# A change to a kernel

A Trainium2 kernel in raw Bass for eight cores. Each change is traced through the code before it is run; then its result is given, and at the end why.

## The inputs

From the reference program:

~~~python
D_MODEL = 1024
BATCH = 4
SEQ = 4096
DEPTH = 1
GRID_W = 64
NA_HEADS = 8
NA_HEAD_DIM = 64
NA_WIDTH = NA_HEADS * NA_HEAD_DIM
NA_WIN_ROWS = 8
NA_WIN_COLS = 16
F_GROUPS = 4
F_GROUP_DIM = 128
F_WIDTH = F_GROUPS * F_GROUP_DIM
MEM_TOKENS = 256
MEM_HEADS = 4
MEM_HEAD_DIM = 128
MEM_WIDTH = MEM_HEADS * MEM_HEAD_DIM
N_BRANCHES = 3
D_FF = 4 * D_MODEL
IN_WIDTH = 3 * NA_WIDTH + F_WIDTH + MEM_WIDTH + N_BRANCHES * D_MODEL
EPS = 1e-6
NEG_INF = -1e30
def setup_inputs(seed: int = 0) -> dict:
    key = jax.random.key(seed)
    ks = jax.random.split(key, 20)
    f32 = jnp.float32
    def w(k, shape, fan_in):
        return jax.random.normal(k, shape, f32) * (fan_in ** -0.5)
    def gain(k, n):
        return 1.0 + 0.02 * jax.random.normal(k, (n,), f32)
    return {
        "x": jax.random.normal(ks[0], (BATCH, SEQ, D_MODEL), f32),
        "mem": jax.random.normal(ks[1], (BATCH, MEM_TOKENS, D_MODEL), f32),
        "norm1_g": gain(ks[2], D_MODEL),
        "w_in": w(ks[3], (D_MODEL, IN_WIDTH), D_MODEL),
        "b_gate": 0.01 * jax.random.normal(ks[4], (N_BRANCHES * D_MODEL,), f32),
        "na_q_g": gain(ks[5], NA_HEAD_DIM),
        "na_k_g": gain(ks[6], NA_HEAD_DIM),
        "na_rpb": 0.1 * jax.random.normal(ks[7], (NA_HEADS, 2 * NA_WIN_ROWS - 1, 2 * NA_WIN_COLS - 1), f32),
        "w_na_o": w(ks[8], (NA_WIDTH, D_MODEL), NA_WIDTH),
        "w_f": w(ks[9], (F_WIDTH, D_MODEL), F_WIDTH),
        "mem_norm_g": gain(ks[10], D_MODEL),
        "w_mem_kv": w(ks[11], (D_MODEL, 2 * MEM_WIDTH), D_MODEL),
        "mem_q_g": gain(ks[12], MEM_HEAD_DIM),
        "mem_k_g": gain(ks[13], MEM_HEAD_DIM),
        "w_mem_o": w(ks[14], (MEM_WIDTH, D_MODEL), MEM_WIDTH),
        "w_out": w(ks[15], (D_MODEL, D_MODEL), D_MODEL),
        "norm2_g": gain(ks[16], D_MODEL),
        "w_ff1": w(ks[17], (D_MODEL, D_FF), D_MODEL),
        "w_ff2": w(ks[18], (D_FF, D_MODEL), D_FF),
    }
~~~

## The kernel

This version passes the check below. Parts that the changes do not touch are left out, as marked.

~~~python
from contextlib import ExitStack
import numpy as np
import ml_dtypes
import concourse.bass as bass
import concourse.mybir as mybir
from concourse.bass_utils import run_bass_kernel_spmd
F32 = mybir.dt.float32
BF16 = mybir.dt.bfloat16
AF = mybir.ActivationFunctionType
ALU = mybir.AluOpType
EPS = 1e-6
NEG = -1e30
D = 1024
SEQ = 4096
NOWN = 2048
NFR = 18
NA_NCH = 13
def na_band(tl):
    if tl < 2:
        return 0, 4, 4 * tl
    return tl - 2, 5, 8
V_G1, V_G2, V_GM, V_BG, V_QG, V_KG, V_MQG, V_MKG = 0, 8, 16, 24, 48, 49, 50, 51
NVEC = 64
NBLK = 17
MEM_BLK = 5
def _mixed(*lists):
    return [it for its in zip(*lists) for it in its]
def _tb(kind, tb):
    return [(kind, tb, hp) for hp in range(4)]
def _vt(t0, n=4):
    return [("v", t, 0) for t in range(t0, t0 + n)]
ITEMS = (_vt(0) + _tb("k", 0) + _tb("q", 0) + _mixed(_vt(4), _tb("k", 1), _tb("q", 1))
         + [("mk", 0, 0), ("mv", 0, 0), ("mk", 0, 2), ("mv", 1, 0)] + _mixed(_vt(8), _tb("k", 2), _tb("q", 2))
         + _mixed(_tb("q", 3)[:3], _tb("k", 3)[:3], _vt(12, 3)) + [("q", 3, 3), ("k", 3, 3), ("k", 4, 0), ("v", 15, 0), ("k", 4, 2)]
         + _vt(16, 2))
NORMED = [i for i, it in enumerate(ITEMS) if it[0] in ("k", "q", "mk")]
UNIT = {i: u for u, i in enumerate(NORMED)}
NU1 = len(NORMED)
LAST_MEM = ITEMS.index(("mv", 1, 0))
LAST_Q = ITEMS.index(("q", 3, 3))
SLOTS = [("f", i) for i in range(30)] + [("q", 0), ("f", 30), ("q", 1), ("f", 31)]
SUMS_AFTER = {0: 1, 5: 2, 9: 3, 13: 4, 17: 5, 21: 6, 24: 7, 26: 8, 28: 9, 31: 10, 34: 11, 37: 12, 40: 13, 43: 14, 46: 15, 49: 16}
SQ_AFTER = {3: 2, 7: 3, 10: 4, **{i: n + 1 for i, n in SUMS_AFTER.items() if 4 <= n < NBLK - 1}}
CAST_AFTER = {1: 1, 6: 2}
WU_AFTER, QZ_AFTER = (34, 41), 53
def h_block(n):
    return n if n < MEM_BLK else n - 1
def is_pair(it):
    return it[0] == "mk" or (it[0] == "k" and it[1] == 4)
BIAS_AT = len(ITEMS) - 4
def blocks_needed(it):
    kind, a, b = it
    if kind in ("mk", "mv"):
        return MEM_BLK + 1
    last = a // 2 if kind == "v" else min(2 * a + 1, 8)
    return (last if last < MEM_BLK else last + 1) + 1
SB = [0]
for _n in range(64):
    SB.append(SB[-1] + (na_band(_n % 16)[1] + 1) // 2)
SCORE_BANKS, OUT_BANKS = (0, 1, 2, 7), (3, 4)
H0, H1 = slice(0, 64), slice(64, 128)
HT_OFF = 0
R1_OFF = 32768
KT_OFF, VA_OFF, QT_OFF = R1_OFF, R1_OFF + 9216, R1_OFF + 18576
KM_OFF, VM_OFF = R1_OFF + 26768, R1_OFF + 27792
W0 = R1_OFF + 28816
ARENA = W0 + 43008
def build():
    nc = bass.Bass("TRN2", target_bir_lowering=False)
    def dram(n, s, d, kind="ExternalInput"):
        return nc.dram_tensor(n, s, d, kind=kind).ap()
    xt_d = dram("xT", [16, 128, 2048], F32)
    memt_d = dram("memT", [128, 2048], F32)
    wqkv_d = dram("w_qkv", [3, 128, 8, 512], F32)
    wu_d = dram("w_u", [128, 8, 512], F32)
    wmq_d = dram("w_mq", [128, 8, 512], F32)
    wg_d = dram("w_gate", [8, 128, 4096], F32)
# ... lines 78 to 82 left out
    vecs_d = dram("vecs", [128, NVEC], F32)
    nab_d = dram("nabias", [4, 128, 2 * NA_NCH, 128], F32)
    tab_d = dram("ftab", [128, 32, 128], BF16)
    cst_d = dram("consts", [128, 4, 128], BF16)
    cwf_d = dram("wftab", [128, 11, 128], BF16)
    xsc_d = dram("xscratch", [64, 2, 32, 512], BF16, kind="Internal")
    y = dram("y", [4, 128, 8, 512], F32, kind="ExternalOutput")
    def wview(w):
        return w.rearrange("(k p) c -> p k c", p=128)
    st = ExitStack()
    with st:
        def sb(n, s, d):
            return st.enter_context(nc.sbuf_tensor(n, s, d))
        def sem(n):
            return st.enter_context(nc.semaphore(n))
        ar = sb("arena", [128, ARENA], BF16)
        def reg(off, n):
            return ar[:, off:off + n]
        def regf(off, n):
            return ar[:, off:off + 2 * n].bitcast(F32)
        cst = sb("cst", [128, 4, 128], BF16)
        vec = sb("vec", [128, NVEC], F32)
# ... lines 105 to 107 left out
        ps = [st.enter_context(nc.psum_tensor("ps%d" % i, [128, 512], F32)) for i in range(8)]
        psb = [p[:].bitcast(BF16) for p in ps]
        ident, blk64, ones, row_dft = cst[:, 0, :], cst[:, 1, :], cst[:, 2, :], cst[:, 3, :]
        HT = reg(HT_OFF, 32768).rearrange("p (k t) -> p k t", k=8)
        KT = reg(KT_OFF, 9216).rearrange("p (h t) -> p h t", h=4)
        Va = reg(VA_OFF, NFR * 520).rearrange("p (f h e) -> p f h e", f=NFR, h=8)
        QT = reg(QT_OFF, 8192).rearrange("p (h t) -> p h t", h=4)
        kmT = reg(KM_OFF, 1024).rearrange("p (h t) -> p h t", h=4)
        vm = reg(VM_OFF, 1024).rearrange("p (c d) -> p c d", c=2)
        xb = [regf(W0 + 4096 * i, 2048) for i in range(3)]
        sq = [reg(W0 + 12288 + 2048 * i, 2048) for i in range(2)]
# ... lines 119 to 123 left out
        wqkv = [reg(W0 + 30720 + 4096 * i, 4096).rearrange("p (k c) -> p k c", k=8) for i in range(3)]
# ... lines 125 to 135 left out
        XT = upper.rearrange("p k (j e) -> p k j e", j=4)
# ... lines 137 to 144 left out
        Z = reg(W0 + 16384, 8192).rearrange("p (m t) -> p m t", m=4)
# ... lines 146 to 150 left out
        cwf = reg(R1_OFF + 16384, 11 * 128).rearrange("p (n c) -> p n c", n=11)
# ... lines 152 to 160 left out
        w2s = [reg(o + 4096, 4096).rearrange("p (k c) -> p k c", k=4) for o in ffw]
        aTs = [upper[:, 4 * i:4 * i + 4, :] for i in range(2)]
        WORDER = ((2, 0), (1, 1), (0, 0))
        wst = [regf(o, 4096).rearrange("p (k c) -> p k c", k=8) for o in (W0 + 22528, QT_OFF)]
        def h_rows(k, r0, n):
            return HT[:, k, r0 * 64:(r0 + n) * 64]
        d_cst = sem("d_cst")
        d_x = [sem("d_x%d" % i) for i in range(3)]
        d_xa = sem("d_xa")
        d_wa, d_wb = [sem("d_wa%d" % i) for i in range(3)], [sem("d_wb%d" % i) for i in range(3)]
        v_cw, a_cw = sem("v_cw"), sem("a_cw")
        d_wkv, d_wu = sem("d_wkv"), sem("d_wu")
        a_warm = sem("a_warm")
        v_vec2, v_one = sem("v_vec2"), sem("v_one")
        a_sq, p_ss, a_ln, a_rs, v_h = sem("a_sq"), sem("p_ss"), sem("a_ln"), sem("a_rs"), sem("v_h")
        p_it, v_it = sem("p_it"), sem("v_it")
# ... lines 177 to 179 left out
        p_s, a_e, v_pm, p_o = sem("p_s"), sem("a_e"), sem("v_pm"), sem("p_o")
# ... lines 181 to 188 left out
        d_wf, d_cwf, p_wf, v_wf = sem("d_wf"), sem("d_cwf"), sem("p_wf"), sem("v_wf")
# ... lines 190 to 196 left out
        FOLD = {0: [(0, 0), (1, 1)], 1: [(2, 2), (3, 3)], 2: [(0, 4), (1, 5), (2, 6), (3, 7)], 3: [(1, 8), (2, 9), (3, 10)]}
        FOLD_FIRST, FOLD_AT = {16: (1,), 18: (5,), 19: (7,)}, {15: (0,), 16: (2,), 17: (3, 4), 18: (6,)}
        FOLD_BANK = (5, 5, 5, 6, 5, 6, 5, 6)
        ZUSE = [(0, 0, "a"), (1, 0, "v"), (2, 64, "v"), (2, 0, "v"), (3, 64, "a")]
        RING = (0, 1, 5, 6, 2, 3, 7, 4)
        def z_bank(q):
            return ps[RING[q % 8]]
        def query_bank(i):
            return ps[i - 2 if i in (2, 3) else 5]
        def score_bank(m, c):
            return ps[(2, 7)[c] if m == 0 else c]
        BR = (0, 2, 1)
        def gate_banks(idx):
            return ps[RING[(2 * idx + 4) % 8]], ps[RING[(2 * idx + 5) % 8]]
        def z_taken(e, q):
            b, i = q // 5, q % 5
            if ZUSE[i][2] == "a":
                e.wait_ge(az, 2 * b + (1 if i == 0 else 2))
            else:
                e.wait_ge(vz, 3 * b + i)
        def sync_prog(e):
            def load_wa(n):
                wi, stage = WORDER[n]
                e.dma_start(out=wst[stage][:, 0:4, :], in_=wqkv_d[wi][:, 0:4, :]).then_inc(d_wa[wi], 16)
            def load_wb(n):
                wi, stage = WORDER[n]
                e.dma_start(out=wst[stage][:, 4:8, :], in_=wqkv_d[wi][:, 4:8, :]).then_inc(d_wb[wi], 16)
            def load_block(n):
                src = memt_d if n == MEM_BLK else xt_d[h_block(n)]
                e.dma_start(out=xb[n % 3], in_=src).then_inc(d_x[n % 3], 16)
            wv, wk, wq = (w for w, _ in WORDER)
            e.dma_start(out=xb[0][:, 0:1024], in_=xt_d[0][:, 0:1024]).then_inc(d_xa, 16)
            e.dma_start(out=xb[0][:, 1024:2048], in_=xt_d[0][:, 1024:2048]).then_inc(d_x[0], 16)
            e.wait_ge(d_xa, 16)
            load_wa(0)
            e.wait_ge(d_x[0], 16)
            load_wb(0)
            e.wait_ge(d_wa[wv], 16)
            load_block(1)
            e.wait_ge(d_wb[wv], 16)
            load_wa(1)
            e.wait_ge(d_x[1], 16)
            load_wb(1)
            e.wait_ge(d_wa[wk], 16)
            load_block(2)
            e.wait_ge(d_wb[wk], 16)
            e.wait_ge(v_cw, 1)
            e.wait_ge(a_cw, 1)
            load_wa(2)
            e.wait_ge(d_x[2], 16)
            load_wb(2)
            e.wait_ge(d_wa[wq], 16)
            for n in range(3, NBLK):
                e.wait_ge(v_h, 8 * (n - 2))
                load_block(n)
            e.wait_ge(p_it, len(ITEMS))
            e.dma_start(out=ftab, in_=tab_d).then_inc(d_tab, 16)
            for i in range(32):
                e.wait_ge(a_x, i + 1)
                for c2 in range(2):
                    e.dma_start(out=xsc_d[i + 32 * c2].rearrange("a j e -> (a j) e"), in_=Xr[i % 4][c2 * 64:(c2 + 1) * 64, :]).then_inc(d_xo[i % 4], 16)
            for s in range(4):
                e.wait_ge(d_xo[s], 32 * 8)
            e.wait_ge(p_u, 32)
            for a in range(2):
                e.dma_start(out=upper[a * 64:(a + 1) * 64], in_=xsc_d[:, a].rearrange("c (k j) e -> c k (j e)", k=8)).then_inc(d_xt, 16)
            e.wait_ge(p_o, 64)
            e.dma_start(out=cwf, in_=cwf_d).then_inc(d_cwf, 16)
            def load_x(tb):
                for h in range(2):
                    e.dma_start(out=x1[tb][:, :, h * 256:(h + 1) * 256], in_=xt_d[2 * tb + h].rearrange("p (k t) -> p k t", k=8)).then_inc(d_xr[tb], 16)
            e.wait_ge(v_mo, 16)
            load_x(0)
# ... lines 270 to 281 left out
        def gpsimd_prog(e):
            def square(i):
                if i == 0:
                    e.wait_ge(v_pm, 48)
                e.wait_ge(m_cp, i + 1)
                if i >= 2:
                    e.wait_ge(m_s, i - 1)
                e.tensor_tensor(out=msq[i % 2], in0=mtq[i % 3], in1=mtq[i % 3], op=ALU.mult).then_inc(m_sq, 1)
            e.wait_ge(v_cw, 3)
            e.wait_ge(a_cw, 3)
            e.dma_start(out=wkv, in_=wview(w_mem_kv)).then_inc(d_wkv, 16)
            e.wait_ge(p_it, LAST_MEM + 1)
            e.dma_start(out=wuf, in_=wu_d[:, 0:4, :]).then_inc(d_wu, 16)
            e.wait_ge(v_wu, 4)
            e.dma_start(out=wuf, in_=wu_d[:, 4:8, :]).then_inc(d_wu, 16)
            e.wait_ge(v_wu, 8)
            e.dma_start(out=nab[0], in_=nab_d[0]).then_inc(d_nab[0], 16)
            e.wait_ge(p_it, LAST_Q + 1)
            e.memset(qzf[0].bitcast(F32), 0.0).then_inc(g_qz, 1)
            e.wait_ge(p_it, len(ITEMS))
            e.memset(qzf[1].bitcast(F32), 0.0).then_inc(g_qz, 1)
            for hp in range(1, 4):
                if hp == 1:
                    e.wait_ge(v_it, len(ITEMS))
                    e.wait_ge(v_h, 8 * NBLK)
                else:
                    e.wait_ge(v_pm, 16 * (hp - 1))
# ... lines 309 to 311 left out
            for i in range(3):
                square(i)
            e.wait_ge(p_o, 64)
            e.dma_start(out=wf, in_=w_f.rearrange("(g p) c -> p g c", p=128)).then_inc(d_wf, 16)
            for dc in range(2):
# ... lines 317 to 336 left out
        def wait_bank_read(e, g):
            grp, i = g // 48, g % 48
            if i < 16:
                e.wait_ge(a_rl, 16 * grp + i + 1)
            else:
                e.wait_ge(v_f2, 32 * grp + i - 16 + 1)
        def ff_bank(g):
            return ps[RING[(g + 6) % 8]]
        def out_bank(w):
            return ps[RING[(4 + w % 6) % 8]]
        def sums_bank(tb):
            return ps[RING[2 + tb % 2]]
        def merged_mul(idx):
            return (idx // 3) * 5 + (1, 2, 4)[idx % 3]
        def tensor_prog(e):
            def token_sums(n):
                out = ps[7][:, (n % 2) * 256:(n % 2) * 256 + 256]
                if n == 0:
                    e.wait_ge(a_sq, 1)
                else:
                    e.wait_ge(a_sq, n + 2)
                if n >= 1:
                    e.wait_ge(a_ln, n)
                for k in range(8):
                    if n == 0 and k == 4:
                        e.wait_ge(a_sq, 2)
                    ins = e.matmul(out, lhsT=ones, rhs=sq[n % 2][:, k * 256:(k + 1) * 256], start=(k == 0), stop=(k == 7))
                ins.then_inc(p_ss, 1)
            def head_sums(i):
                u = UNIT[i]
                if u >= 2:
                    e.wait_ge(f_ln, u - 1)
                e.wait_ge(f_sq, u + 1)
                mat = ones if ITEMS[i][0] == "mk" else blk64
                e.matmul(ps[5 + u % 2][:], lhsT=mat, rhs=hsq[u % 2], start=True, stop=True).then_inc(f_s, 1)
            def project(i):
                kind, a, b = it = ITEMS[i]
                out = ps[i % 5][:]
                if i >= 5:
                    e.wait_ge(v_it, i - 4)
                if i > 0:
                    e.wait_ge(v_h, 8 * blocks_needed(it))
                if kind in ("mk", "mv"):
                    e.wait_ge(d_wkv, 16)
                else:
                    n = "vkq".index(kind) + 1
                    e.wait_ge(v_cw, n)
                    if i > 0:
                        e.wait_ge(a_cw, n)
                if is_pair(it):
                    for n in (b, b + 1):
                        half = out[:, (n - b) * 256:(n - b) * 256 + 256]
                        for k in range(8):
                            if kind == "mk":
                                ins = e.matmul(half, lhsT=wkv[:, k, n * 128:(n + 1) * 128], rhs=hm[:, k, :], start=(k == 0), stop=(k == 7))
                            else:
                                ins = e.matmul(half, lhsT=wqkv[1][:, k, n * 128:(n + 1) * 128], rhs=h_rows(k, 32, 4), start=(k == 0), stop=(k == 7))
                    ins.then_inc(p_it, 1)
                    return
                for k in range(8):
                    if i == 0:
                        e.wait_ge(v_h, k + 1)
                        if k == 4:
                            e.wait_ge(a_cw, 1)
                    if kind == "v":
                        ins = e.matmul(out, lhsT=h_rows(k, 2 * a, 2), rhs=wqkv[2][:, k, :], start=(k == 0), stop=(k == 7))
                    elif kind == "mv":
                        ins = e.matmul(out, lhsT=hm[:, k, a * 128:(a + 1) * 128], rhs=wkv[:, k, 512:1024], start=(k == 0), stop=(k == 7))
                    else:
                        w = wqkv["qkv".index(kind)][:, k, b * 128:(b + 1) * 128]
                        ins = e.matmul(out, lhsT=w, rhs=h_rows(k, 8 * a, 8), start=(k == 0), stop=(k == 7))
                ins.then_inc(p_it, 1)
            e.wait_ge(d_cst, 32)
            token_sums(0)
            for i in range(len(ITEMS)):
                project(i)
                if i - 1 in UNIT:
                    head_sums(i - 1)
                if i in SUMS_AFTER:
                    token_sums(SUMS_AFTER[i])
            def slot_in(t, half):
                kind, i = SLOTS[t]
                out = ps[5 + t % 2][:]
# ... lines 420 to 432 left out
                if half == 1:
                    ins.then_inc(p_u if kind == "f" else p_mq, 1)
            def slot_out(t):
                kind, i = SLOTS[t]
                out = ps[5 + t % 2][:]
                if kind == "f":
                    e.wait_ge(v_u, i + 1)
                    e.matmul(out, lhsT=row_dft, rhs=Ur[i % 2], start=True, stop=True).then_inc(p_x, 1)
                else:
                    e.wait_ge(m_sq, i + 1)
                    e.matmul(out, lhsT=ones, rhs=msq[i % 2], start=True, stop=True).then_inc(m_s, 1)
# ... lines 444 to 457 left out
            def outputs(n):
                hp, tl, par = n // 16, n % 16, n % 2
                b0, nb, voff = na_band(tl)
                e.wait_ge(v_pm, n + 1)
                if n >= 2:
                    e.wait_ge(a_ot, n - 1)
                for hh in range(2):
                    for j in range(nb):
                        ins = e.matmul(ps[OUT_BANKS[par]][:, hh * 65:(hh + 1) * 65], lhsT=PTm[n % 3][:, j * 256 + hh * 128:j * 256 + (hh + 1) * 128],
                                       rhs=Va[:, b0 + j, 2 * hp + hh, :], start=(j == 0), stop=(j == nb - 1))
                ins.then_inc(p_o, 1)
            def turn_outputs(n):
                par = n % 2
                e.wait_ge(v_on, n + 1)
                e.transpose(out=psb[OUT_BANKS[par]][:, 512:640], in_=onb[par][:], identity=ident).then_inc(p_ot, 1)
            def query_projection(i):
                h, tb = i // 4, i % 4
                if i in (2, 3):
                    e.wait_ge(a_e, 179 + i)
                elif i == 4:
                    e.wait_ge(m_ln, 2)
                else:
                    e.wait_ge(m_cp, i)
                for k in range(8):
                    ins = e.matmul(query_bank(i)[:], lhsT=wmq[:, k, h * 128:(h + 1) * 128], rhs=h_rows(k, 8 * tb, 8), start=(k == 0), stop=(k == 7))
                ins.then_inc(p_mq, 1)
# ... lines 484 to 616 left out
            def norm_sums(w):
                tb, d = w // 8, w % 8
                if d == 0 and tb >= 2:
                    e.wait_ge(n_ln, tb - 1)
                elif w == 0:
                    e.wait_ge(a_g, 96)
                elif w == 8:
                    e.wait_ge(v_m, 160)
                e.wait_ge(n_sq, w + 1)
                e.matmul(sums_bank(tb)[:], lhsT=ones, rhs=nsq[w % 4], start=(d == 0), stop=(d == 7)).then_inc(n_s, 1)
# ... lines 627 to 672 left out
                    ins.then_inc(p_f2, 1)
        def scalar_prog(e):
            def token_squares(n):
                if n == 0:
                    e.wait_ge(d_xa, 16)
                    e.activation(out=sq[0][:, 0:1024], in_=xb[0][:, 0:1024], func=AF.Square).then_inc(a_sq, 1)
                    e.wait_ge(d_x[0], 16)
                    e.activation(out=sq[0][:, 1024:2048], in_=xb[0][:, 1024:2048], func=AF.Square).then_inc(a_sq, 1)
                    return
                e.wait_ge(d_x[n % 3], 16 * (n // 3 + 1))
                if n >= 2:
                    e.wait_ge(p_ss, n - 1)
                e.activation(out=sq[n % 2], in_=xb[n % 3], func=AF.Square).then_inc(a_sq, 1)
            def token_rstd(n):
                e.wait_ge(p_ss, n + 1)
                if n >= 2:
                    e.wait_ge(v_h, 8 * (n - 1))
                r = rs[n % 2]
                e.activation(out=r, in_=ps[7][:, (n % 2) * 256:(n % 2) * 256 + 256], func=AF.Ln, scale=1.0 / D, bias=EPS).then_inc(a_ln, 1)
                e.wait_ge(a_ln, n + 1)
                e.activation(out=r, in_=r, func=AF.Exp, scale=-0.5).then_inc(a_rs, 1)
            def head_squares(i):
                u = UNIT[i]
                e.wait_ge(p_it, i + 1)
                if u >= 2:
                    e.wait_ge(f_s, u - 1)
                e.activation(out=hsq[u % 2], in_=ps[i % 5][:], func=AF.Square).then_inc(f_sq, 1)
            def head_rstd(i):
                u, t = UNIT[i], tf[UNIT[i] % 2]
                inv = 1.0 / 128 if ITEMS[i][0] == "mk" else 1.0 / 64
                e.wait_ge(f_s, u + 1)
                if u >= 2:
                    e.wait_ge(v_it, NORMED[u - 2] + 1)
                e.activation(out=t, in_=ps[5 + u % 2][:], func=AF.Ln, scale=inv, bias=EPS).then_inc(f_ln, 1)
                e.wait_ge(f_ln, u + 1)
                e.activation(out=t, in_=t, func=AF.Exp, scale=-0.5).then_inc(f_ex, 1)
            def cast_w(n):
                wi, stage = WORDER[n]
                e.wait_ge(d_wb[wi], 16)
                e.activation(out=wqkv[wi][:, 4:8, :], in_=wst[stage][:, 4:8, :], func=AF.Copy).then_inc(a_cw, 1)
            def bias_exp(hp, piece):
                if piece == 0:
                    e.wait_ge(d_nab[hp % 2], 16 * (hp // 2 + 1))
                c = slice(*((0, 7), (7, 14), (14, 20), (20, 26))[piece])
                e.activation(out=nab[hp % 2][:, c, :], in_=nab[hp % 2][:, c, :], func=AF.Exp).then_inc(a_nab, 1)
            e.dma_start(out=cst[:], in_=cst_d).then_inc(d_cst, 16)
            e.dma_start(out=vec[:], in_=vecs_d).then_inc(d_cst, 16)
            e.wait_ge(v_one, 1)
            e.activation(out=vec2[:, 3:4], in_=vec2[:, 2:3], func=AF.Square).then_inc(a_warm, 1)
            token_squares(0)
            token_rstd(0)
            cast_w(0)
            token_squares(1)
            for i in range(len(ITEMS)):
# ... lines 727 to 729 left out
                    head_rstd(i - 1)
                if i in SUMS_AFTER:
                    token_rstd(SUMS_AFTER[i])
                if i in CAST_AFTER:
                    cast_w(CAST_AFTER[i])
                if i in SQ_AFTER:
                    token_squares(SQ_AFTER[i])
                if i >= BIAS_AT:
                    bias_exp(0, i - BIAS_AT)
            def query_ln(u):
                t1 = mtf[u % 2]
                if u >= 2:
                    e.wait_ge(v_mq, u - 1)
                e.wait_ge(m_s, u + 1)
                e.activation(out=t1, in_=ps[5 if u < 2 else 6][:], func=AF.Ln, scale=1.0 / 128, bias=EPS).then_inc(m_ln, 1)
            def query_rstd(u):
                t1 = mtf[u % 2]
                e.wait_ge(m_ln, u + 1)
                e.activation(out=t1, in_=t1, func=AF.Exp, scale=-0.5).then_inc(m_ex, 1)
            for s in range(68):
                if s == 62:
                    query_ln(0)
                if s >= 4:
                    n = s - 4
                    hp, tl, par = n // 16, n % 16, n % 2
                    e.wait_ge(p_ot, n + 1)
                    e.activation(out=oT[:, hp, tl * 128:(tl + 1) * 128], in_=psb[OUT_BANKS[par]][:, 512:640], func=AF.Copy).then_inc(a_ot, 1)
                if s < 64:
                    n, tl, par = s, s % 16, s % 2
# ... lines 759 to 761 left out
                    for bi in range((nb + 1) // 2):
                        use = SB[n] + bi
                        ncol = min(512, (nb - 2 * bi) * 256)
                        e.wait_ge(p_s, use + 1)
                        e.activation(out=PTr[par][:, bi * 512:bi * 512 + ncol], in_=ps[SCORE_BANKS[use % 4]][:, 0:ncol], func=AF.Exp).then_inc(a_e, 1)
                if s == 62:
                    query_rstd(0)
# ... lines 769 to 771 left out
                if s % 2 == 1 and s // 2 < 34 and SLOTS[s // 2][0] == "f":
                    i = SLOTS[s // 2][1]
                    e.wait_ge(p_x, i + 1)
                    if i >= 4:
                        e.wait_ge(d_xo[i % 4], 32 * (i // 4))
                    e.activation(out=Xr[i % 4], in_=ps[5 + s // 2 % 2][:], func=AF.Copy).then_inc(a_x, 1)
                if s // 16 < 3 and s % 16 >= 12:
                    bias_exp(s // 16 + 1, s % 16 - 12)
            for i in range(3, 21):
                if i < 19:
# ... lines 782 to 786 left out
                    for c in range(2):
                        e.wait_ge(p_ms, 2 * m + c + 1)
                        e.activation(out=pt[(2 * m + c) % 4], in_=score_bank(m, c)[:], func=AF.Exp).then_inc(a_me, 1)
                if i >= 5:
                    m = i - 5
# ... lines 792 to 817 left out
            def norm_rstd(tb):
                r = nrs[tb % 2]
                if tb >= 2:
                    e.wait_ge(v_ht, 8 * (tb - 1))
                e.wait_ge(n_s, 8 * tb + 8)
                e.activation(out=r, in_=sums_bank(tb)[:], func=AF.Ln, scale=1.0 / D, bias=EPS).then_inc(n_ln, 1)
                e.wait_ge(n_ln, tb + 1)
                e.activation(out=r, in_=r, func=AF.Exp, scale=-0.5).then_inc(n_rs, 1)
# ... lines 826 to 861 left out
        def vector_prog(e):
            def token_scale(n):
                e.wait_ge(a_rs, n + 1)
                gcol = V_GM if n == MEM_BLK else V_G1
                b = h_block(n)
                for k in range(8):
                    dst = hm[:, k, :] if n == MEM_BLK else HT[:, k, 256 * b:256 * b + 256]
                    e.scalar_tensor_tensor(out=dst, in0=xb[n % 3][:, k * 256:(k + 1) * 256], scalar=vec[:, gcol + k:gcol + k + 1],
                                           in1=rs[n % 2], op0=ALU.mult, op1=ALU.mult).then_inc(v_h, 1)
            def take(i):
                kind, a, b = it = ITEMS[i]
                src = ps[i % 5][:]
                if kind == "v":
                    e.wait_ge(p_it, i + 1)
                    e.tensor_copy(out=Va[:, a, :, 0:64], in_=src.rearrange("p (h d) -> p h d", h=8)).then_inc(v_it, 1)
                    return
                if kind == "mv":
                    e.wait_ge(p_it, i + 1)
                    e.tensor_copy(out=vm[:, a, :], in_=src).then_inc(v_it, 1)
                    return
# ... lines 882 to 894 left out
                if it == ("q", 0, 0):
                    e.wait_ge(v_cw, 2)
                    e.wait_ge(a_cw, 2)
                e.scalar_tensor_tensor(out=dst, in0=src, scalar=gain, in1=t, op0=ALU.mult, op1=ALU.mult).then_inc(v_it, 1)
            e.memset(vec2[:, 2:3], 1.0).then_inc(v_one, 1)
            e.memset(Va[:, :, :, 64:65], 1.0).then_inc(v_one, 1)
            e.wait_ge(d_cst, 32)
            e.tensor_scalar(out=vec2[:, 0:1], in0=vec[:, V_QG:V_QG + 1], scalar1=0.125, scalar2=None, op0=ALU.mult).then_inc(v_vec2, 1)
            e.tensor_scalar(out=vec2[:, 1:2], in0=vec[:, V_MQG:V_MQG + 1], scalar1=float(128 ** -0.5), scalar2=None, op0=ALU.mult).then_inc(v_vec2, 1)
            e.wait_ge(v_vec2, 2)
            e.wait_ge(v_one, 2)
            def fold_wu(half):
                e.wait_ge(d_wu, 16 * (half + 1))
                w = wu[:, 4 * half:4 * half + 4, :]
                A, B = wuf[:, :, 0:256], wuf[:, :, 256:512]
                A4, B4 = A.rearrange("p k (g i) -> p k g i", g=4), B.rearrange("p k (g i) -> p k g i", g=4)
                e.tensor_tensor(out=w[:, :, 0:256], in0=A, in1=B, op=ALU.add).then_inc(v_wu, 1)
                e.tensor_tensor(out=w[:, :, 260:512].rearrange("p k (g i) -> p k g i", g=4), in0=A4[:, :, :, 1:64], in1=B4[:, :, :, 1:64], op=ALU.subtract).then_inc(v_wu, 1)
                e.wait_ge(v_wu, 4 * half + 1)
                e.tensor_copy(out=w[:, :, 0:256:64], in_=A[:, :, 0:256:64]).then_inc(v_wu, 1)
                e.tensor_copy(out=w[:, :, 256:260], in_=B[:, :, 0:256:64]).then_inc(v_wu, 1)
            def copy_queries(hp):
                for hh, pr in enumerate((H0, H1)):
                    e.tensor_copy(out=qzz[hp % 2][pr, :, hh, :], in_=QT[pr, hp, :].rearrange("p (t q) -> p t q", t=16)).then_inc(v_qz, 1)
            def cast_w(n):
                wi, stage = WORDER[n]
                e.wait_ge(d_wa[wi], 16)
                e.tensor_copy(out=wqkv[wi][:, 0:4, :], in_=wst[stage][:, 0:4, :]).then_inc(v_cw, 1)
            cast_w(0)
            token_scale(0)
            for i in range(len(ITEMS)):
# ... lines 926 to 939 left out
            def copy_mem_queries(i, bank):
                e.wait_ge(p_mq, i + 1)
                if i >= 3:
                    e.wait_ge(m_sq, i - 2)
                    e.wait_ge(v_mq, i - 2)
                e.tensor_copy(out=mtq[i % 3], in_=bank[:]).then_inc(m_cp, 1)
            def scale_mem_queries(u):
                e.wait_ge(m_ex, u + 1)
                if u >= 2:
                    e.wait_ge(p_ms, 2 * (u - 1))
                e.wait_ge(m_cp, u + 1)
                e.scalar_tensor_tensor(out=mqb[u % 2], in0=mtq[u % 3], scalar=vec2[:, 1:2], in1=mtf[u % 2], op0=ALU.mult, op1=ALU.mult).then_inc(v_mq, 1)
            for s in range(67):
# ... lines 953 to 960 left out
                if s >= 3:
                    n = s - 3
                    par = n % 2
                    pov = ps[OUT_BANKS[par]][:, 0:130].rearrange("p (h e) -> p h e", h=2)
                    e.wait_ge(p_o, n + 1)
                    e.reciprocal(out=rc[:, 2 * par:2 * par + 2], in_=pov[:, :, 64]).then_inc(v_r, 1)
                    if n >= 2:
# ... lines 968 to 992 left out
            def store_wf(q):
                m, half = q // 2, q % 2
                e.wait_ge(p_wf, q + 1)
                e.tensor_copy(out=Wf2[:, m, half * 512:(half + 1) * 512], in_=ps[FOLD_BANK[q]][:]).then_inc(v_wf, 1)
# ... lines 997 to 1036 left out
            def normed(tb, d):
                e.wait_ge(n_rs, tb + 1)
                e.scalar_tensor_tensor(out=h2T[:, d, tb * 512:(tb + 1) * 512], in0=x1[tb][:, d, :], scalar=vec[:, V_G2 + d:V_G2 + d + 1],
                                       in1=nrs[tb % 2], op0=ALU.mult, op1=ALU.mult).then_inc(v_ht, 1)
# ... lines 1041 to 1061 left out
            def _(e):
                tensor_prog(e)
            @block.scalar
            def _(e):
                scalar_prog(e)
            @block.vector
            def _(e):
                vector_prog(e)
            @block.gpsimd
            def _(e):
                gpsimd_prog(e)
            @block.sync
            def _(e):
                sync_prog(e)
    return nc
def _grid_rows(hf):
    r = np.arange(64)
    return r if hf == 0 else 63 - r
# ... lines 1080 to 1099 left out
def _bf16(a):
    return np.ascontiguousarray(a.astype(np.float32)).astype(ml_dtypes.bfloat16)
def _row_dft(hf):
    out = np.zeros((64, 2, 2, 2, 32))
    r, j = _grid_rows(hf)[:, None], np.arange(32)[None, :]
    ang = 2.0 * np.pi * ((r * j) % 64) / 64.0
    im = -np.sin(ang)
    im[:, 0] = np.where(r[:, 0] % 2 == 0, 1.0, -1.0)
    for c in range(2):
        out[:, c, c, 0] = np.cos(ang)
        out[:, c, c, 1] = im
    return out.reshape(128, 128)
# ... lines 1112 to 1127 left out
def _fold_tables():
    m = np.arange(128)
    nrm = 1.0 / np.sqrt(4096.0 * 128.0)
    full = np.zeros((4, 128, 512))
    for g in range(4):
        for i in range(64):
            full[g, :, g * 64 + i] = np.cos(2.0 * np.pi * ((m * i) % 128) / 128.0) * nrm
        full[g, :, 256 + g] = np.where(m % 2 == 0, 1.0, -1.0) * nrm
        for i in range(1, 64):
            full[g, :, 260 + g * 63 + i - 1] = np.sin(2.0 * np.pi * ((m * i) % 128) / 128.0) * nrm
    pick = [(0, 0), (1, 0), (2, 1), (3, 1), (0, 2), (1, 2), (2, 2), (3, 2), (1, 3), (2, 3), (3, 3)]
    return _bf16(np.stack([full[g][:, c * 128:(c + 1) * 128] for g, c in pick], axis=1))
def _consts(hf):
    c = np.zeros((128, 4, 128))
    c[:, 0] = np.eye(128)
    c[:64, 1, :64] = 1.0
    c[64:, 1, 64:] = 1.0
    c[:, 2] = 1.0
    c[:, 3] = _row_dft(hf)
    return _bf16(c)
def _vecs(norm1_g, norm2_g, mem_norm_g, b_gate, na_q_g, na_k_g, mem_q_g, mem_k_g):
    v = np.zeros((128, NVEC), np.float32)
    v[:, V_G1:V_G1 + 8] = np.asarray(norm1_g, np.float32).reshape(8, 128).T
    v[:, V_G2:V_G2 + 8] = np.asarray(norm2_g, np.float32).reshape(8, 128).T
    v[:, V_GM:V_GM + 8] = np.asarray(mem_norm_g, np.float32).reshape(8, 128).T
    v[:, V_BG:V_BG + 24] = np.asarray(b_gate, np.float32).reshape(24, 128).T
    v[:, V_QG] = np.tile(np.asarray(na_q_g, np.float32), 2)
    v[:, V_KG] = np.tile(np.asarray(na_k_g, np.float32), 2)
    v[:, V_MQG] = np.asarray(mem_q_g, np.float32)
    v[:, V_MKG] = np.asarray(mem_k_g, np.float32)
    return v
def _chunks(w):
    return np.ascontiguousarray(w.reshape(-1, 128, w.shape[1]).transpose(1, 0, 2))
def make_in_maps(x, mem, norm1_g, w_in, b_gate, na_q_g, na_k_g, na_rpb, w_na_o, w_f,
                 mem_norm_g, w_mem_kv, mem_q_g, mem_k_g, w_mem_o, w_out, norm2_g, w_ff1, w_ff2):
    f = lambda a: np.ascontiguousarray(np.asarray(a, np.float32))
    x, mem, w_in, w_ff1, w_ff2 = f(x), f(mem), f(w_in), f(w_ff1), f(w_ff2)
    i = np.arange(64)
    cols = np.concatenate([g * 128 + i for g in range(4)] + [g * 128 + np.where(i == 0, 64, 128 - i) for g in range(4)])
# ... lines 1167 to 1170 left out
        gates = [_chunks(w_in[:, 2560 + br * 1024:2560 + (br + 1) * 1024])[:, :, sl].reshape(128, 1024) for br in range(3)]
        w_gate[dc] = np.concatenate(gates + [na_o[:, :, sl].reshape(128, 512), mem_o[:, :, sl].reshape(128, 512)], axis=1)
    shared = {
        "w_qkv": np.stack([_chunks(w_in[:, 512 * n:512 * (n + 1)]) for n in range(3)]),
        "w_u": _chunks(w_in[:, 1536:2048][:, cols]),
        "w_mq": _chunks(w_in[:, 2048:2560]),
        "w_gate": w_gate,
# ... lines 1178 to 1193 left out
_NC_CACHE = {}
def kernel(**inputs):
    maps = make_in_maps(**inputs)
    if "nc" not in _NC_CACHE:
        _NC_CACHE["nc"] = build()
    nc = _NC_CACHE["nc"]
    res = run_bass_kernel_spmd(nc, maps, core_ids=list(range(8)))
    out = np.zeros((4, SEQ, D), np.float32)
    for c in range(8):
        b, hf = c // 2, c % 2
        own = np.asarray(res.results[c]["y"]).transpose(0, 3, 2, 1).reshape(32, 64, D)
        out[b].reshape(64, 64, D)[_grid_rows(hf)[:32]] = own
    return out
~~~

## The check

Each version is built for the chip and then run in the instruction-level simulator with its race detector on. The run must end, and the outputs must be finite and agree with the reference within bounds. A version can fail by a data race, a semaphore race, a deadlock, NaN or inf, wrong values, a read of memory that it has not written, or a refusal by the build. The simulator fills memory that was never written with NaN and refuses most reads of bytes that still belong to an earlier tile.

## Change 1, to the kernel above

~~~diff
--- before.py
+++ after.py
@@ -29,19 +29,20 @@
     return [(kind, tb, hp) for hp in range(4)]
 def _vt(t0, n=4):
     return [("v", t, 0) for t in range(t0, t0 + n)]
-ITEMS = (_vt(0) + _tb("k", 0) + _tb("q", 0) + _mixed(_vt(4), _tb("k", 1), _tb("q", 1))
-         + [("mk", 0, 0), ("mv", 0, 0), ("mk", 0, 2), ("mv", 1, 0)] + _mixed(_vt(8), _tb("k", 2), _tb("q", 2))
-         + _mixed(_tb("q", 3)[:3], _tb("k", 3)[:3], _vt(12, 3)) + [("q", 3, 3), ("k", 3, 3), ("k", 4, 0), ("v", 15, 0), ("k", 4, 2)]
-         + _vt(16, 2))
+_K1, _Q1, _K2, _Q2, _K3, _Q3 = _tb("k", 1), _tb("q", 1), _tb("k", 2), _tb("q", 2), _tb("k", 3), _tb("q", 3)
+ITEMS = (_vt(0) + _tb("k", 0)[:3] + _vt(4, 1) + _tb("k", 0)[3:] + _vt(5, 1) + _tb("q", 0)[:2] + _vt(6, 1) + _tb("q", 0)[2:] + _vt(7, 1)
+         + _mixed(_K1, _Q1, _vt(8)) + [("mk", 0, 0), ("mv", 0, 0), ("mk", 0, 2), ("mv", 1, 0)]
+         + _mixed(_K2[:2], _Q2[:2], _vt(12, 2)) + _mixed(_K2[2:], _Q2[2:]) + _mixed(_Q3[:2], _K3[:2], _vt(14, 2))
+         + _mixed(_Q3[2:], _K3[2:], [("k", 4, 0), ("k", 4, 2)]) + _vt(16, 2))
 NORMED = [i for i, it in enumerate(ITEMS) if it[0] in ("k", "q", "mk")]
 UNIT = {i: u for u, i in enumerate(NORMED)}
 NU1 = len(NORMED)
 LAST_MEM = ITEMS.index(("mv", 1, 0))
 LAST_Q = ITEMS.index(("q", 3, 3))
 SLOTS = [("f", i) for i in range(30)] + [("q", 0), ("f", 30), ("q", 1), ("f", 31)]
-SUMS_AFTER = {0: 1, 5: 2, 9: 3, 13: 4, 17: 5, 21: 6, 24: 7, 26: 8, 28: 9, 31: 10, 34: 11, 37: 12, 40: 13, 43: 14, 46: 15, 49: 16}
+SUMS_AFTER = {0: 1, 4: 2, 8: 3, 12: 4, 15: 5, 19: 6, 22: 7, 25: 8, 28: 9, 31: 10, 34: 11, 37: 12, 40: 13, 43: 14, 46: 15, 49: 16}
 SQ_AFTER = {3: 2, 7: 3, 10: 4, **{i: n + 1 for i, n in SUMS_AFTER.items() if 4 <= n < NBLK - 1}}
-CAST_AFTER = {1: 1, 6: 2}
+CAST_AFTER = {1: 1, 7: 2}
 WU_AFTER, QZ_AFTER = (34, 41), 53
 def h_block(n):
     return n if n < MEM_BLK else n - 1
@@ -71,7 +72,7 @@
         return nc.dram_tensor(n, s, d, kind=kind).ap()
     xt_d = dram("xT", [16, 128, 2048], F32)
     memt_d = dram("memT", [128, 2048], F32)
-    wqkv_d = dram("w_qkv", [3, 128, 8, 512], F32)
+    wqkv_d = dram("w_qkv", [3, 2, 128, 8, 256], F32)
     wu_d = dram("w_u", [128, 8, 512], F32)
     wmq_d = dram("w_mq", [128, 8, 512], F32)
     wg_d = dram("w_gate", [8, 128, 4096], F32)
@@ -161,7 +162,7 @@
         w2s = [reg(o + 4096, 4096).rearrange("p (k c) -> p k c", k=4) for o in ffw]
         aTs = [upper[:, 4 * i:4 * i + 4, :] for i in range(2)]
         WORDER = ((2, 0), (1, 1), (0, 0))
-        wst = [regf(o, 4096).rearrange("p (k c) -> p k c", k=8) for o in (W0 + 22528, QT_OFF)]
+        wst = [[regf(o + 4096 * h, 2048).rearrange("p (k c) -> p k c", k=8) for h in range(2)] for o in (W0 + 22528, QT_OFF)]
         def h_rows(k, r0, n):
             return HT[:, k, r0 * 64:(r0 + n) * 64]
         d_cst = sem("d_cst")
@@ -215,37 +216,26 @@
             else:
                 e.wait_ge(vz, 3 * b + i)
         def sync_prog(e):
-            def load_wa(n):
+            def load_w(n):
                 wi, stage = WORDER[n]
-                e.dma_start(out=wst[stage][:, 0:4, :], in_=wqkv_d[wi][:, 0:4, :]).then_inc(d_wa[wi], 16)
-            def load_wb(n):
-                wi, stage = WORDER[n]
-                e.dma_start(out=wst[stage][:, 4:8, :], in_=wqkv_d[wi][:, 4:8, :]).then_inc(d_wb[wi], 16)
+                e.dma_start(out=wst[stage][0], in_=wqkv_d[wi, 0]).then_inc(d_wa[wi], 16)
+                e.dma_start(out=wst[stage][1], in_=wqkv_d[wi, 1]).then_inc(d_wb[wi], 16)
+            def load_halves(n):
+                e.dma_start(out=xb[n][:, 0:1024], in_=xt_d[n][:, 0:1024]).then_inc(d_xa, 16)
+                e.dma_start(out=xb[n][:, 1024:2048], in_=xt_d[n][:, 1024:2048]).then_inc(d_x[n], 16)
             def load_block(n):
                 src = memt_d if n == MEM_BLK else xt_d[h_block(n)]
                 e.dma_start(out=xb[n % 3], in_=src).then_inc(d_x[n % 3], 16)
-            wv, wk, wq = (w for w, _ in WORDER)
-            e.dma_start(out=xb[0][:, 0:1024], in_=xt_d[0][:, 0:1024]).then_inc(d_xa, 16)
-            e.dma_start(out=xb[0][:, 1024:2048], in_=xt_d[0][:, 1024:2048]).then_inc(d_x[0], 16)
-            e.wait_ge(d_xa, 16)
-            load_wa(0)
-            e.wait_ge(d_x[0], 16)
-            load_wb(0)
-            e.wait_ge(d_wa[wv], 16)
-            load_block(1)
-            e.wait_ge(d_wb[wv], 16)
-            load_wa(1)
-            e.wait_ge(d_x[1], 16)
-            load_wb(1)
-            e.wait_ge(d_wa[wk], 16)
+            e.dma_start(out=cst[:], in_=cst_d).then_inc(d_cst, 16)
+            e.dma_start(out=vec[:], in_=vecs_d).then_inc(d_cst, 16)
+            load_halves(0)
+            load_w(0)
+            load_halves(1)
+            load_w(1)
             load_block(2)
-            e.wait_ge(d_wb[wk], 16)
             e.wait_ge(v_cw, 1)
             e.wait_ge(a_cw, 1)
-            load_wa(2)
-            e.wait_ge(d_x[2], 16)
-            load_wb(2)
-            e.wait_ge(d_wa[wq], 16)
+            load_w(2)
             for n in range(3, NBLK):
                 e.wait_ge(v_h, 8 * (n - 2))
                 load_block(n)
@@ -255,13 +245,13 @@
                 e.wait_ge(a_x, i + 1)
                 for c2 in range(2):
                     e.dma_start(out=xsc_d[i + 32 * c2].rearrange("a j e -> (a j) e"), in_=Xr[i % 4][c2 * 64:(c2 + 1) * 64, :]).then_inc(d_xo[i % 4], 16)
+            e.wait_ge(p_o, 64)
+            e.dma_start(out=cwf, in_=cwf_d).then_inc(d_cwf, 16)
             for s in range(4):
                 e.wait_ge(d_xo[s], 32 * 8)
             e.wait_ge(p_u, 32)
             for a in range(2):
                 e.dma_start(out=upper[a * 64:(a + 1) * 64], in_=xsc_d[:, a].rearrange("c (k j) e -> c k (j e)", k=8)).then_inc(d_xt, 16)
-            e.wait_ge(p_o, 64)
-            e.dma_start(out=cwf, in_=cwf_d).then_inc(d_cwf, 16)
             def load_x(tb):
                 for h in range(2):
                     e.dma_start(out=x1[tb][:, :, h * 256:(h + 1) * 256], in_=xt_d[2 * tb + h].rearrange("p (k t) -> p k t", k=8)).then_inc(d_xr[tb], 16)
@@ -287,8 +277,7 @@
                 if i >= 2:
                     e.wait_ge(m_s, i - 1)
                 e.tensor_tensor(out=msq[i % 2], in0=mtq[i % 3], in1=mtq[i % 3], op=ALU.mult).then_inc(m_sq, 1)
-            e.wait_ge(v_cw, 3)
-            e.wait_ge(a_cw, 3)
+            e.wait_ge(v_cw, 4)
             e.dma_start(out=wkv, in_=wview(w_mem_kv)).then_inc(d_wkv, 16)
             e.wait_ge(p_it, LAST_MEM + 1)
             e.dma_start(out=wuf, in_=wu_d[:, 0:4, :]).then_inc(d_wu, 16)
@@ -351,15 +340,15 @@
         def tensor_prog(e):
             def token_sums(n):
                 out = ps[7][:, (n % 2) * 256:(n % 2) * 256 + 256]
-                if n == 0:
-                    e.wait_ge(a_sq, 1)
+                if n < 2:
+                    e.wait_ge(a_sq, 2 * n + 1)
                 else:
-                    e.wait_ge(a_sq, n + 2)
+                    e.wait_ge(a_sq, n + 3)
                 if n >= 1:
                     e.wait_ge(a_ln, n)
                 for k in range(8):
-                    if n == 0 and k == 4:
-                        e.wait_ge(a_sq, 2)
+                    if n < 2 and k == 4:
+                        e.wait_ge(a_sq, 2 * n + 2)
                     ins = e.matmul(out, lhsT=ones, rhs=sq[n % 2][:, k * 256:(k + 1) * 256], start=(k == 0), stop=(k == 7))
                 ins.then_inc(p_ss, 1)
             def head_sums(i):
@@ -369,20 +358,32 @@
                 e.wait_ge(f_sq, u + 1)
                 mat = ones if ITEMS[i][0] == "mk" else blk64
                 e.matmul(ps[5 + u % 2][:], lhsT=mat, rhs=hsq[u % 2], start=True, stop=True).then_inc(f_s, 1)
+            def wait_weights(kind, half):
+                if kind == "q":
+                    e.wait_ge(v_cw, 3 + half)
+                else:
+                    e.wait_ge((v_cw, a_cw)[half], "vk".index(kind) + 1)
+            def project_half(i, half):
+                wait_weights("v", half)
+                cols = slice(256 * half, 256 * half + 256)
+                for k in range(8):
+                    if i == 0 and half == 0:
+                        e.wait_ge(v_h, k + 1)
+                    ins = e.matmul(ps[i][:, cols], lhsT=h_rows(k, 2 * i, 2), rhs=wqkv[2][:, k, cols], start=(k == 0), stop=(k == 7))
+                if half == 1:
+                    ins.then_inc(p_it, 1)
             def project(i):
                 kind, a, b = it = ITEMS[i]
                 out = ps[i % 5][:]
                 if i >= 5:
                     e.wait_ge(v_it, i - 4)
-                if i > 0:
-                    e.wait_ge(v_h, 8 * blocks_needed(it))
+                e.wait_ge(v_h, 8 * blocks_needed(it))
                 if kind in ("mk", "mv"):
                     e.wait_ge(d_wkv, 16)
                 else:
-                    n = "vkq".index(kind) + 1
-                    e.wait_ge(v_cw, n)
-                    if i > 0:
-                        e.wait_ge(a_cw, n)
+                    wait_weights(kind, 0 if kind == "v" or b < 2 else 1)
+                    if kind == "v":
+                        wait_weights(kind, 1)
                 if is_pair(it):
                     for n in (b, b + 1):
                         half = out[:, (n - b) * 256:(n - b) * 256 + 256]
@@ -394,10 +395,6 @@
                     ins.then_inc(p_it, 1)
                     return
                 for k in range(8):
-                    if i == 0:
-                        e.wait_ge(v_h, k + 1)
-                        if k == 4:
-                            e.wait_ge(a_cw, 1)
                     if kind == "v":
                         ins = e.matmul(out, lhsT=h_rows(k, 2 * a, 2), rhs=wqkv[2][:, k, :], start=(k == 0), stop=(k == 7))
                     elif kind == "mv":
@@ -408,8 +405,13 @@
                 ins.then_inc(p_it, 1)
             e.wait_ge(d_cst, 32)
             token_sums(0)
+            project_half(0, 0)
+            project_half(1, 0)
             for i in range(len(ITEMS)):
-                project(i)
+                if i < 2:
+                    project_half(i, 1)
+                else:
+                    project(i)
                 if i - 1 in UNIT:
                     head_sums(i - 1)
                 if i in SUMS_AFTER:
@@ -673,11 +675,11 @@
                     ins.then_inc(p_f2, 1)
         def scalar_prog(e):
             def token_squares(n):
-                if n == 0:
-                    e.wait_ge(d_xa, 16)
-                    e.activation(out=sq[0][:, 0:1024], in_=xb[0][:, 0:1024], func=AF.Square).then_inc(a_sq, 1)
-                    e.wait_ge(d_x[0], 16)
-                    e.activation(out=sq[0][:, 1024:2048], in_=xb[0][:, 1024:2048], func=AF.Square).then_inc(a_sq, 1)
+                if n < 2:
+                    e.wait_ge(d_xa, 16 * (n + 1))
+                    e.activation(out=sq[n][:, 0:1024], in_=xb[n][:, 0:1024], func=AF.Square).then_inc(a_sq, 1)
+                    e.wait_ge(d_x[n], 16)
+                    e.activation(out=sq[n][:, 1024:2048], in_=xb[n][:, 1024:2048], func=AF.Square).then_inc(a_sq, 1)
                     return
                 e.wait_ge(d_x[n % 3], 16 * (n // 3 + 1))
                 if n >= 2:
@@ -709,14 +711,12 @@
             def cast_w(n):
                 wi, stage = WORDER[n]
                 e.wait_ge(d_wb[wi], 16)
-                e.activation(out=wqkv[wi][:, 4:8, :], in_=wst[stage][:, 4:8, :], func=AF.Copy).then_inc(a_cw, 1)
+                e.activation(out=wqkv[wi][:, :, 256:512], in_=wst[stage][1], func=AF.Copy).then_inc(a_cw, 1)
             def bias_exp(hp, piece):
                 if piece == 0:
                     e.wait_ge(d_nab[hp % 2], 16 * (hp // 2 + 1))
                 c = slice(*((0, 7), (7, 14), (14, 20), (20, 26))[piece])
                 e.activation(out=nab[hp % 2][:, c, :], in_=nab[hp % 2][:, c, :], func=AF.Exp).then_inc(a_nab, 1)
-            e.dma_start(out=cst[:], in_=cst_d).then_inc(d_cst, 16)
-            e.dma_start(out=vec[:], in_=vecs_d).then_inc(d_cst, 16)
             e.wait_ge(v_one, 1)
             e.activation(out=vec2[:, 3:4], in_=vec2[:, 2:3], func=AF.Square).then_inc(a_warm, 1)
             token_squares(0)
@@ -730,8 +730,8 @@
                     head_rstd(i - 1)
                 if i in SUMS_AFTER:
                     token_rstd(SUMS_AFTER[i])
-                if i in CAST_AFTER:
-                    cast_w(CAST_AFTER[i])
+                if i in CAST_AFTER and CAST_AFTER[i] == 1:
+                    cast_w(1)
                 if i in SQ_AFTER:
                     token_squares(SQ_AFTER[i])
                 if i >= BIAS_AT:
@@ -919,7 +919,10 @@
             def cast_w(n):
                 wi, stage = WORDER[n]
                 e.wait_ge(d_wa[wi], 16)
-                e.tensor_copy(out=wqkv[wi][:, 0:4, :], in_=wst[stage][:, 0:4, :]).then_inc(v_cw, 1)
+                e.tensor_copy(out=wqkv[wi][:, :, 0:256], in_=wst[stage][0]).then_inc(v_cw, 1)
+                if n == 2:
+                    e.wait_ge(d_wb[wi], 16)
+                    e.tensor_copy(out=wqkv[wi][:, :, 256:512], in_=wst[stage][1]).then_inc(v_cw, 1)
             cast_w(0)
             token_scale(0)
             for i in range(len(ITEMS)):
@@ -1171,7 +1174,7 @@
         gates = [_chunks(w_in[:, 2560 + br * 1024:2560 + (br + 1) * 1024])[:, :, sl].reshape(128, 1024) for br in range(3)]
         w_gate[dc] = np.concatenate(gates + [na_o[:, :, sl].reshape(128, 512), mem_o[:, :, sl].reshape(128, 512)], axis=1)
     shared = {
-        "w_qkv": np.stack([_chunks(w_in[:, 512 * n:512 * (n + 1)]) for n in range(3)]),
+        "w_qkv": np.stack([np.stack([_chunks(w_in[:, 256 * n:256 * (n + 1)]) for n in (2 * m, 2 * m + 1)]) for m in range(3)]),
         "w_u": _chunks(w_in[:, 1536:2048][:, cols]),
         "w_mq": _chunks(w_in[:, 2048:2560]),
         "w_gate": w_gate,
~~~

### Trace

1. The hunks in order, without judgement.
- ITEMS, SUMS_AFTER and CAST_AFTER: new item order, so new bank turns `ps[i % 5]` and new block deadlines.
- `w_qkv` becomes `[3, 2, 128, 8, 256]`; `wst` becomes two stages of two column halves.
- sync_prog: `cst` and `vec` move to SP. `load_halves(0)` and `load_halves(1)` both use `d_xa`. The pacing waits go, and `cwf` loads earlier.
- gpsimd_prog: the `wkv` load now waits `v_cw >= 4` only.
- tensor_prog: `a_sq` counts change, and `wait_weights` and `project_half` are new, on `ps[0]` and `ps[1]`.
- scalar_prog: block 1 is squared in halves, casts take column halves, and the third ACT cast is removed.
- vector_prog: third weight, two casts. Host: `w_qkv` is packed by halves.
Parts of sync_prog, gpsimd_prog, take and make_in_maps, and the vector item loop, are left out and are not guessed at.

2. Does the new ITEMS order keep every item, and is each block normalised in time? Positions: v0-v3 at 0-3; k0 at 4, 5, 6, 8; v4 at 7, v5 at 9; q0 at 10, 11, 13, 14; v6 at 12, v7 at 15. The k1/q1/v8-11 mix fills 16-27, the memory items 28-31, k2/q2/v12-13 fill 32-41, and 42-53 hold the q3/k3 mix with v14, v15 and both k4 pairs. v16 and v17 are 54 and 55. That makes 56 items, as before.
Deadlines: v4 at 7 needs 3 blocks, and sums 2 follow item 4. v6 at 12 needs 4, sums 3 follow 8. v8 at 18 needs 5, sums 4 follow 12. v10 at 24 needs 7, sums 6 follow 19. v12 at 34 needs 8, sums 7 follow 22. q3 at 42 needs 9, sums 8 follow 25. The k4 pair at 50 needs 10, sums 9 follow 28. No PE item waits on sums that PE issues later.

3. Do the square counts agree? ACT increments `a_sq` to 1, 2 for block 0, 3, 4 for block 1 and 5 for block 2. PE waits 1 and 2, then `2 * n + 1` = 3 and 4, then `n + 3` = 5. Block 16 gives 19 both ways. `sq[1]` has no earlier user at n=1; n=2 reuses `sq[0]` behind `p_ss >= 1`. Counts agree.

4. Are the weight columns and casts consistent? On the host, for m, the halves are columns 512m..512m+255 and 512m+256..512m+511, each `[128, 8, 256]`, matching each destination. Vector casts half 0 of v, k, q at `v_cw` = 1, 2, 3 and half 1 of q at 4; ACT casts half 1 of v and k at `a_cw` = 1, 2. `wait_weights("q", half)` wants 3 or 4; "k" with half 1 wants `a_cw >= 2`; the full-width v item waits on both. The pair k4, b=2 uses columns 256..511 and picks half 1. Each matmul waits for the columns it reads.

5. Can `project_half` spoil a bank? `ps[0][:, 0:256]` finishes its 8 matmuls with stop, then `ps[1][:, 0:256]`, then `ps[0][:, 256:512]` starts. By the Trainium skill's PSUM page, a first matmul clears the bank's written bits but not its data. The first half is finished, receives no further accumulation and keeps its values. `p_it` rises only at half 1, so the consumer reads a complete bank. Item 1's first half reads tokens 128..255, all of block 0, after `v_h` reached 8 in the preceding call. Closed by `e.wait_ge(v_h, k + 1)`.

6. Can a staging buffer be overwritten early? `load_w(2)` reuses `wst[0]` behind `v_cw >= 1` and `a_cw >= 1`, the two readers of load 0. `wst[1]` spans QT_OFF..QT_OFF+8191, exactly QT; `take` of q0 holds `v_cw >= 2` and `a_cw >= 2` before overwriting it. For `wkv`, whose offset is left out, the removed `a_cw >= 3` stood for ACT's read of the third weight; that read is now Vector's, counted in `v_cw >= 4`. That count also follows the load that waited for `a_cw >= 1`. `wst[0]` is therefore free.

7. Does the earlier `cwf` load clobber Va or hang? Its elements R1+16384..17791 lie in Va, whose last PE reads are counted by `p_o >= 64`, a wait that travelled with it. The printed `outputs` waits on `v_pm` and `a_ot`, not on `d_xt`, so no printed cycle appears.

8. With the pacing waits removed, which loads share a semaphore in flight? SP issues, with no wait anywhere between: `cst`, `vec`, half a of block 0 (`d_xa`), half b (`d_x[0]`), `wa`, `wb`, then half a of block 1 (`d_xa` again), half b (`d_x[1]`), and so on.
- `d_cst` is awaited at 32, the total of both loads: safe.
- `d_wa[wi]` and `d_wb[wi]` each belong to one load.
- `d_x[0]`, `d_x[1]` and `d_x[2]` get one load each; the next load on each comes after `e.wait_ge(v_h, 8 * (n - 2))`.
- `d_xa` gets two increments of 16, and its first wait is `e.wait_ge(d_xa, 16 * (n + 1))` with n=0, that is 16.

9. Is the `d_xa >= 16` wait tied to block 0's half? The Trainium skill's DMA page says a DMA's 16 is made of single increments from engines that finish independently, completion is not FIFO per issuing engine, and two in-flight DMAs sharing a semaphore can satisfy the wait early. Here, 12 increments of block 0's half plus 4 of block 1's half give 16. ACT then squares `xb[0][:, 0:1024]` while some of its partitions have not landed.
Does anything order the second `d_xa` load behind ACT's wait? Its predecessors on SP are only DMA issues; the first SP wait, `e.wait_ge(v_cw, 1)`, comes after `load_w(1)` and `load_block(2)`. Nothing orders it. The old code used `d_xa` for one load only. The wait for 32 at n=1 is a total and is sound, but it comes after the first read.

10. Weighing. The weight split, item order, counts, banks and staging reuse close on printed lines. The remaining fault is the `d_xa` wait for 16, which increments of either of two unordered loads can meet, at the first input read. The unordered pair exists on every schedule, though stale data would appear only on some. The corresponding access race on `xb[0]` is a consequence of the same ambiguous wait. The forecast is a semaphore race on `d_xa`; the residual doubt is whether the detector treats two loads on one queue as ordered.

Verdict before the run: it fails with a semaphore race (chance of passing: 14 in 100).

### Result

The version failed with a semaphore race.

~~~text
SemaphoreRace: Activation (I-7533) waits for semaphore $104 d_xa >= 16, which can be met by SP (I-12464) (incremented it to 16) and also by SP (I-12468) (incremented it to 32): on hardware the wait may pass after either.
~~~

## Trying a fix

Step 9 found this fault. The message's $104 is `d_xa`: Activation (I-7533) waits for 16, while SP's I-12464 and I-12468 are the two halves' loads, the second bringing it to 32. The repair needs one count per load, without restoring the pacing waits.

~~~diff
--- before.py
+++ after.py
@@ -168,5 +168,5 @@
         d_cst = sem("d_cst")
         d_x = [sem("d_x%d" % i) for i in range(3)]
-        d_xa = sem("d_xa")
+        d_xa = [sem("d_xa%d" % i) for i in range(2)]
         d_wa, d_wb = [sem("d_wa%d" % i) for i in range(3)], [sem("d_wb%d" % i) for i in range(3)]
         v_cw, a_cw = sem("v_cw"), sem("a_cw")
@@ -222,5 +222,5 @@
                 e.dma_start(out=wst[stage][1], in_=wqkv_d[wi, 1]).then_inc(d_wb[wi], 16)
             def load_halves(n):
-                e.dma_start(out=xb[n][:, 0:1024], in_=xt_d[n][:, 0:1024]).then_inc(d_xa, 16)
+                e.dma_start(out=xb[n][:, 0:1024], in_=xt_d[n][:, 0:1024]).then_inc(d_xa[n], 16)
                 e.dma_start(out=xb[n][:, 1024:2048], in_=xt_d[n][:, 1024:2048]).then_inc(d_x[n], 16)
             def load_block(n):
@@ -677,5 +677,5 @@
             def token_squares(n):
                 if n < 2:
-                    e.wait_ge(d_xa, 16 * (n + 1))
+                    e.wait_ge(d_xa[n], 16)
                     e.activation(out=sq[n][:, 0:1024], in_=xb[n][:, 0:1024], func=AF.Square).then_inc(a_sq, 1)
                     e.wait_ge(d_x[n], 16)
~~~

Each element of `d_xa` now receives one load of 16, so neither wait can be met by the other block's half. `d_x[0]` and `d_x[1]` gain their next counts only behind `v_h`, after Activation's waits. One more semaphore is taken; the left-out declarations hide the total, and a left-out use of `d_xa` would break the build, though none is likely. A second fault in the left-out item loops or `wkv` placement remains the main doubt. Chance of passing: 86 in 100.

The patched version passed the check.

The pass confirms that one semaphore per half load removes the reported race, and no second fault showed in the simulator; the patched version was not run on a chip. The patch cures the fault and adds no order: both halves of blocks 0 and 1 may still be in flight together. It gives up only one more semaphore. The forecast's remark that no left-out use of `d_xa` was likely was a guess, and the passing build bears it out.

## Why change 1 failed

By the Trainium skill's DMA page, a semaphore counts the completions of engines that finish independently, so two loads in flight on one semaphore can fill a count early. A chip can be harmed: the page records stale partitions measured on trn2 for such sharing. A chip run of this kernel: not run. Before change 1, `d_xa` had a single load, so its 16 could come from nowhere else.

The trace in hindsight. The cause named is the reported one. Step 8 found the shared semaphore, and step 9 decided it.

Recounted, the 56 items, the 19 of `a_sq` at block 16 and the `cwf` span all hold. Step 6 rests partly on the left-out offset of `wkv`, and step 7 covers printed waits only.

The result settles step 10's doubt: for the wait on `d_xa`, the detector does not take the increments of these two loads as ordered just because both were issued on SP's queue. The possible stale read of `xb[0]` was not reported as a race of its own. The patched version's pass supports the closed steps in the simulator.

To carry over. When a change removes the waits between loads, list the loads that can be in flight on each semaphore. A wait below their total is safe only where each increment that it does not count is ordered after the wait or after the increments that it counts. Where neither holds, give each load its own semaphore or restore such an order.
